# A change to a kernel

A Trainium2 kernel in raw Bass. Each change is traced through the code before it is run; then its result is given, and at the end why.

## The inputs

From the reference program:

~~~python
D_MODEL = 1024
BATCH = 1
SEQ = 256
DEPTH = 2
CHUNK = 64
N_MIXERS = 2
N_CONV_LAYERS = (DEPTH + 1) // 2
N_MLA_LAYERS = DEPTH // 2
CONV_WIDTH = 31
MLA_HEADS = 8
MLA_NOPE = 128
MLA_ROPE = 64
MLA_V = 128
MLA_Q_RANK = 384
MLA_KV_RANK = 256
ROPE_THETA = 10000.0
Q_BLOCK = 128
PEER_HEADS = 8
PEER_N_KEYS = 128
PEER_N_EXPERTS = PEER_N_KEYS * PEER_N_KEYS
PEER_D_QUERY = 256
PEER_TOPK = 16
PEER_TOKEN_BLOCK = 128
LN_EPS = 1e-5
RMS_EPS = 1e-6
DEEPNORM_ALPHA = (2 * DEPTH) ** 0.25
DEEPNORM_BETA = (8 * DEPTH) ** -0.25
kernel_name = 'hybrid_conv_mla_peer_deepnorm'
_drawn_inputs = setup_inputs
def setup_inputs(seed: int = 0) -> dict:
    key = jax.random.key(seed)
    ks = jax.random.split(key, 32)
    f32 = jnp.float32
    D, L, Lc, Lm = D_MODEL, DEPTH, N_CONV_LAYERS, N_MLA_LAYERS
    nrm = lambda k, shape, s: jax.random.normal(k, shape, f32) * s
    gain = lambda k, shape: 1.0 + 0.02 * jax.random.normal(k, shape, f32)
    x = jax.random.normal(ks[0], (BATCH, SEQ, D), f32)
    offsets = jax.random.randint(ks[1], (BATCH, 1), 0, 4096, dtype=jnp.int32)
    positions = offsets + jnp.arange(SEQ, dtype=jnp.int32)[None, :]
    return {
        'x': x,
        'positions': positions,
        'conv_w_in': nrm(ks[2], (Lc, D, 2 * D), D ** -0.5),
        'conv_b_in': nrm(ks[3], (Lc, 2 * D), 0.02),
        'conv_w_dw': nrm(ks[4], (Lc, CONV_WIDTH, D), CONV_WIDTH ** -0.5),
        'conv_b_dw': nrm(ks[5], (Lc, D), 0.02),
        'conv_ln_g': gain(ks[6], (Lc, D)),
        'conv_ln_b': nrm(ks[7], (Lc, D), 0.02),
        'conv_w_out': nrm(ks[8], (Lc, D, D), D ** -0.5 * DEEPNORM_BETA),
        'conv_b_out': nrm(ks[9], (Lc, D), 0.02),
        'mla_w_in': nrm(ks[10], (Lm, D, MLA_Q_RANK + MLA_KV_RANK + MLA_ROPE), D ** -0.5),
        'mla_q_norm': gain(ks[11], (Lm, MLA_Q_RANK)),
        'mla_kv_norm': gain(ks[12], (Lm, MLA_KV_RANK)),
        'mla_w_uq': nrm(ks[13], (Lm, MLA_Q_RANK, MLA_HEADS * (MLA_NOPE + MLA_ROPE)), MLA_Q_RANK ** -0.5),
        'mla_w_uk': nrm(ks[14], (Lm, MLA_KV_RANK, MLA_HEADS * MLA_NOPE), MLA_KV_RANK ** -0.5),
        'mla_w_uv': nrm(ks[15], (Lm, MLA_KV_RANK, MLA_HEADS * MLA_V), MLA_KV_RANK ** -0.5 * DEEPNORM_BETA),
        'mla_w_out': nrm(ks[16], (Lm, MLA_HEADS * MLA_V, D), (MLA_HEADS * MLA_V) ** -0.5 * DEEPNORM_BETA),
        'peer_w_q': nrm(ks[17], (L, D, PEER_HEADS * PEER_D_QUERY), D ** -0.5),
        'peer_sub_keys': nrm(ks[18], (L, 2, PEER_N_KEYS, PEER_D_QUERY // 2), (PEER_D_QUERY // 2) ** -0.5),
        'peer_u': nrm(ks[19], (L, PEER_N_EXPERTS, D), D ** -0.5),
        'peer_v': nrm(ks[20], (L, PEER_N_EXPERTS, D), DEEPNORM_BETA),
        'ln1_g': gain(ks[21], (L, D)),
        'ln1_b': nrm(ks[22], (L, D), 0.02),
        'ln2_g': gain(ks[23], (L, D)),
        'ln2_b': nrm(ks[24], (L, D), 0.02),
    }
def setup_inputs(seed=0):
    import zlib
    import numpy as np
    out = dict(_drawn_inputs(seed))
    spreads = {}
    factors = {'mla_q_norm': 8.0, 'mla_kv_norm': 8.0}
    for name, (base, spread) in spreads.items():
        noise = np.random.default_rng([zlib.crc32(name.encode()), seed]).standard_normal(out[name].shape)
        drawn = base * np.exp(spread * noise) if base else spread * noise
        out[name] = __import__('jax').numpy.asarray(drawn.astype(out[name].dtype))
    for name, factor in factors.items():
        out[name] = (out[name] * factor).astype(out[name].dtype)
    return out
~~~

## The kernel

This version passes the check below. Parts that the changes do not touch are left out, as marked.

~~~python
from contextlib import ExitStack
import concourse.bass as bass
from concourse import mybir
F32 = mybir.dt.float32
F32R = mybir.dt.float32r
F16 = mybir.dt.float16
I32 = mybir.dt.int32
U32 = mybir.dt.uint32
ACT = mybir.ActivationFunctionType
ALU = mybir.AluOpType
AX = mybir.AxisListType
P = 128
D = 1024
T = 256
HALVES = T // P
KD = D // P
DEPTH = 2
# ... lines 18 to 20 left out
TAPS = 31
# ... lines 22 to 35 left out
PER_GROUP = KD // GROUPS
# ... lines 37 to 43 left out
PH = 8
NKEYS = 128
TOPK = 16
# ... lines 47 to 64 stand in the diff
OUT_EARLY = (12, 15, 19)
# ... lines 66 to 73 stand in the diff
_g = 0
for _name, _n in STREAM:
# ... lines 76 to 79 left out
PROJECTED = {"wq0": KD}
# ... lines 81 to 83 left out
PARTS = 2
PART = KD // PARTS
# ... lines 86 to 88 left out
C_BIN, C_BDW, C_LNG, C_LNB, C_TAPS = 0, 2 * KD, 3 * KD, 4 * KD, 5 * KD
CONV_COLS = 5 * KD + KD * TAPS
M_FREQ = KQ + KKV
MLA_COLS = KQ + KKV + 1
# ... lines 93 to 99 stand in the diff
for _n, _room in enumerate((91, 99, 107, 44, 52)):
    far("conv_out", RING + _n, _room)
for _n, _room in enumerate((64, 75, 83, 0)):
    far("wq0", _n, _room)
U_FAR, U_FAR_FROM = (40, 48, 56), 9
for _layer in range(DEPTH):
    for _i in range(U_FAR_FROM, EARLY):
        _k = (_i - U_FAR_FROM) % (len(U_FAR) + RING)
# ... lines 108 to 121 stand in the diff
    far("wq1", _n, _room)
OUT_LOWS_POOL = [FIRST["conv_out"] + _n for _n in (1, 2, 3, 4, 5, 7)]
USED_BEFORE = {}
# ... lines 125 to 131 stand in the diff
    n = c - FIRST["v0"] if c < FIRST["mla_in"] else c - FIRST["v1"]
    return min(_g - 1, c + RING + max(0, n - GROW_FROM + 1) // GROW_EVERY)
# ... lines 134 to 140 stand in the diff
    first = bank_of(EARLY + 2 * pair)
    return slice(first, first + 2)
# ... lines 143 to 149 stand in the diff
        def sem(name):
            return ctx.enter_context(nc.semaphore(name))
# ... lines 152 to 158 stand in the diff
        xT_high, xT_low = xT[:, :, 0, :], xT[:, :, 1, :]
        cross = sb("cross", [P, 2, T])
        x = sb("x", [P, HALVES, D])
        aux = sb("aux", [P, 3 * D])
        ident = sb("ident", [P, P])
        ones = sb("ones", [P, P])
        index2 = sb("index2", [P, BATCHES, 2, BATCH, 2], F16)
        gate2 = sb("gate2", [P, BATCHES, 2, BATCH, 2], F16)
        iota16 = sb("iota16", [P, P], F16)
# ... lines 168 to 178 stand in the diff
        value_gate = room(52, KD * T).rearrange("p (k t) -> p k t", k=KD)
        padded = room(14, KD * ROW).rearrange("p (k t) -> p k t", k=KD)
        conv = room(24, KD * T).rearrange("p (k t) -> p k t", k=KD)
        rows_n = room(32, HALVES * D).rearrange("p (h n) -> p h n", h=HALVES)
# ... lines 183 to 198 left out
        gate_scaled = room(90, T)
# ... lines 200 to 208 left out
        chosen = aux[:, 16 * P:16 * P + 3 * T].rearrange("p (q t) -> p q t", q=3)
# ... lines 210 to 228 left out
        att_st = room(72, 64)
        uq_w = room(74, 12 * KQ * P).rearrange("p (j k c) -> p j k c", k=KQ, c=P)
# ... lines 231 to 239 stand in the diff
        first_landed = sem("first_half_block_landed")
        second_landed = sem("second_half_block_landed")
# ... lines 242 to 249 left out
        ln_in = [sem(f"ln_rows_in_{n}") for n in range(2 * DEPTH)]
# ... lines 251 to 255 left out
        a_high = sem("a_high_made")
        a_low = sem("a_low_made")
# ... lines 258 to 283 left out
        chosen_ok = sem("experts_chosen")
# ... lines 285 to 287 left out
        cross_ok = sem("cross_products_copied")
        sum_ok = sem("cross_products_added")
# ... lines 290 to 318 left out
        att_t = sem("attention_transposed")
        att_c = sem("attention_probsT")
# ... lines 321 to 326 stand in the diff
        def high_at(c):
            if c in FAR:
                return far_homes[:, FAR[c]:FAR[c] + 4, :].rearrange("p b t -> p (b t)")
# ... lines 330 to 334 left out
        def group_bank(h, g):
            bank = ((work[:, 0, :], y[:, 2, :], work[:, 1, :], y[:, 3, :]),
                    (work[:, 2, :], work[:, 0, :], work[:, 3, :], work[:, 1, :]))[h][g]
            return bank[:, 0:PER_GROUP * P].rearrange("p (k t) -> p k t", t=P)
        def row_bank(h, k):
            at = k % PART * P
# ... lines 341 to 343 left out
        def row_group(h, g):
            if g == GROUPS - 1:
                return y[:, 0, PER_GROUP * h * P:PER_GROUP * (h + 1) * P]
            at = PER_GROUP * g % PART * P
            return work[:, 2 * h + PER_GROUP * g // PART, at:at + PER_GROUP * P]
        def tap(k, w):
            at = C_TAPS + k * TAPS + w
            return conv_p[:, at:at + 1]
        def spread_gates(b):
            q = b % 2
# ... lines 354 to 364 stand in the diff
                sp.dma_start(raw[:, slot, :], src[c - FIRST[name]]).then_inc(landed[slot], 16)
            for part in range(X_PARTS):
                ks = slice(X_PART * part, X_PART * (part + 1))
                sp.dma_start(xT_in[:, ks, :], x_cols[:, ks, :]).then_inc(xT_in_ok[part], 16)
                if part < 2:
                    cols = slice(part * D // 2, (part + 1) * D // 2)
                    sp.dma_start(raw[:, 0, cols], blocks["conv_in"][0][:, cols]).then_inc(
                        (first_landed, landed[0])[part], 16)
            sp.wait_ge(first_landed, 16)
            for part, ready in ((0, second_landed), (1, landed[1])):
                cols = slice(part * D // 2, (part + 1) * D // 2)
                sp.dma_start(raw[:, 1, cols], blocks["conv_in"][1][:, cols]).then_inc(ready, 16)
            sp.wait_ge(landed[0], 16)
            load("conv_in", 2)
            sp.wait_ge(xT_in_ok[X_PARTS - 1], 16)
            sp.dma_start(conv_p, conv_par).then_inc(conv_par_in, 16)
# ... lines 381 to 388 stand in the diff
            for part in range(PARTS):
                cols = slice(part * D // PARTS, (part + 1) * D // PARTS)
                sp.wait_ge(x_ready[1], PARTS * (2 * DEPTH - 1) + part + 1)
# ... lines 392 to 398 stand in the diff
        @block.gpsimd
        def _(pool):
# ... lines 401 to 405 left out
            nc.gpsimd.memset(ident[:], 0.0).then_inc(pool_fill, 1)
# ... lines 407 to 413 left out
            pool.wait_ge(high_made, 1)
            nc.gpsimd.tensor_tensor(low[:, 0, right], raw[:, 0, right], high[:, 0, right].bitcast(F32),
                                    ALU.subtract).then_inc(low_made[0], 1)
            low_stage(3, FIRST["conv_out"] + 1)
            for w in range(2, TAPS):
# ... lines 419 to 422 left out
                nc.gpsimd.tensor_tensor(total, products[:, w - 2, :] if w < 4 else total, product,
                                        ALU.add).then_inc(pool_step, 1)
            pool.wait_ge(pool_step, TAPS - 2)
            nc.gpsimd.tensor_tensor(conv[:, POOL_CHUNK, :], pool_sums[:, 0, :], pool_sums[:, 1, :],
                                    ALU.add).then_inc(pool_conv, 1)
            for c in OUT_LOWS_POOL:
# ... lines 429 to 435 stand in the diff
                    nc.gpsimd.memset(k_masked, 0.0).then_inc(consts, 1)
# ... lines 437 to 439 left out
                    low_stage(FIRST["mla_out"] + RING, FIRST["wq1"] + LEAD["wq1"])
# ... lines 441 to 447 stand in the diff
                for c in (c0, c0 + 1):
                    wait_low(c)
# ... lines 450 to 471 stand in the diff
                        pe.wait_ge(emptied, c - BANKS + 1 - first + PROJECTED[name])
                elif name == "conv_in":
                    out_ = work[:, c % BANKS, 0:T]
                    if c >= BANKS:
                        chunk, gate = divmod(c - BANKS, 2)
                        pe.wait_ge(emptied if gate else glu_ok, chunk + 1)
                else:
                    out_ = work[:, c % RING, 0:T]
                    full = first + LEAD.get(name, 0)
                    if c >= full + RING:
                        pe.wait_ge(emptied, c - RING + 1 - full + PROJECTED[name])
                w_high, w_low = high_at(c), low_at(c)
                for k in range(KD):
# ... lines 485 to 490 left out
                    elif c in (0, 1) and k == PART:
# ... lines 492 to 498 stand in the diff
                        mm.then_inc(xT_free, 1)
                mm.then_inc(block_used, 1)
            def project_wide(name, c):
                full = FIRST[name] + LEAD[name]
                wait_low(c)
                if c >= full + RING:
                    pe.wait_ge(emptied, c - RING + 1 - full + PROJECTED[name])
                both = work[:, c % RING, :].rearrange("p (s t) -> p s t", s=2)
                w_high, w_low = high_at(c), low_at(c)
                for k in range(KD):
                    cols = slice(k * P, (k + 1) * P)
                    nc.tensor.matmul(both, w_high[:, cols], xT[:, k], start=(k == 0), stop=False)
                for k in range(KD):
                    cols = slice(k * P, (k + 1) * P)
                    mm = nc.tensor.matmul(both[:, 0, :], w_low[:, cols], xT_high[:, k, :],
                                          start=False, stop=(k == KD - 1))
                mm.then_inc(block_used, 1)
            def project(name, lo=0, hi=None, splits=None):
                first = FIRST[name]
                for c in range(first + lo, first + (hi or BLOCKS[name])):
                    project_block(name, c, splits if c == first else None)
            def lead(name, norm, h, blocks, width, out_, turn=False):
                rows = slice(h * P, (h + 1) * P)
                for m in blocks:
# ... lines 523 to 525 left out
                    w_high, w_low = high_at(c), low_at(c)
                    for n_in in range(D // width):
# ... lines 528 to 530 left out
                        cols = slice(n_in * width, (n_in + 1) * width)
# ... lines 532 to 535 left out
                    if h == HALVES - 1:
                        mm.then_inc(block_used, 1)
# ... lines 538 to 540 left out
            def turn_rows(dst, src, n):
                for j in range(n):
                    cols = slice(j * P, (j + 1) * P)
                    mm = nc.tensor.transpose(dst[:, cols], src[:, cols], ident[:])
                return mm
            def combine_block(a_slot, c, start, stop, halves=range(HALVES), sides=range(2)):
                w_high, w_low = high_at(c), low_at(c)
                for h in halves:
                    rows = slice(h * P, (h + 1) * P)
# ... lines 550 to 554 left out
                if HALVES - 1 in halves and 1 in sides:
# ... lines 556 to 561 stand in the diff
                    mm = part(n, (1,), (0,))
                mm.then_inc(y_left, 1)
                for i, n in enumerate(blocks):
# ... lines 565 to 567 left out
            def combine_tail(first, norm, wait_block, whole, wait_half=None):
                def part(n, halves, sides=range(2)):
                    return combine_block(n, first + n, whole and n == 0, n == TAIL - 1, halves, sides)
                for n in range(TAIL):
                    wait_block(first + n)
                    mm = part(n, (0,))
                mm.then_inc(y_half, 1)
                combine_second_half(part, norm, range(TAIL), TURN_AFTER[min(norm, 1)], wait_half)
# ... lines 576 to 645 left out
            for layer in range(DEPTH):
# ... lines 647 to 747 left out
                wq, norm = f"wq{layer}", 2 * layer
# ... lines 749 to 778 left out
                def spread(b):
                    before = batches_before(layer)
                    pe.wait_ge(hots_ok, before + b + 1)
                    if b >= 2:
                        pe.wait_ge(gated, before + b - 1)
                        pe.wait_ge(placed, before + b - 1)
                    q = b % 2
                    for t in range(BATCH):
                        cols = slice(t % 4 * NKEYS, (t % 4 + 1) * NKEYS)
# ... lines 788 to 794 left out
                for pair in range(PAIRS):
                    project_merged(layer, pair)
                    if pair in BATCH_OF:
                        spread(BATCH_OF[pair])
# ... lines 799 to 804 stand in the diff
                    wait_low(c)
                    pe.wait_ge(a_low, c + 1 - first + NKEYS * layer)
                for c in range(first, end_of[v] - TAIL):
                    wait_both(c)
                    combine_block((c - first) % KD, c, c == first, False)
                combine_tail(end_of[v] - TAIL, 2 * layer + 1, wait_both, False)
        @block.scalar
        def _(act):
            A = nc.scalar.activation
            def load_table(function, n):
                A(warm[:, n:n + 1], ones[:, 0:1], function)
            rounded = [0]
# ... lines 817 to 824 stand in the diff
            def highs_to(c):
                for n in range(rounded[0], c + 1):
                    make_high(n)
            def project(name, empty, first=0):
                g0 = FIRST[name]
                for c in range(g0 + first, end_of[name]):
                    act.wait_ge(block_used, c + 1)
                    highs_to(c + RING)
                    empty(c - g0, work[:, c % RING, 0:T])
            def ln_rows(n, rows=None):
                for r in rows or range(LN_ROWS[n]):
                    act.dma_start(aux[:, r * D:(r + 1) * D],
                                  ln_par[n, r:r + 1, :].to_broadcast([P, D])).then_inc(ln_in[n], 16)
            def std(n, h):
# ... lines 839 to 841 left out
                A(stats[:, 30 + h:31 + h], stats[:, 28 + h:29 + h], ACT.Sqrt).then_inc(std_ok, 1)
            def split_xT(n, h):
                for part in range(PARTS):
                    act.wait_ge(x_turned, PARTS * (HALVES * n + h) + part + 1)
                    A(xT_high[:, PART * part:PART * (part + 1), h * P:(h + 1) * P],
                      work[:, 2 * h + part, :].rearrange("p (k t) -> p k t", t=P),
                      ACT.Copy).then_inc(xT_hi_ok, 1)
# ... lines 849 to 942 left out
            for layer in range(DEPTH):
                if layer == 1:
# ... lines 945 to 975 left out
                    def exps(h):
                        act.wait_ge(att_m, h + 1)
                        for q in range(HALVES):
                            cols = slice(q * P, q * P + (q + 1) * P)
                            n = 4 * (h % 2) + q
                            mm = A(probs[:, h % 2, cols], probs[:, h % 2, cols], ACT.Exp,
                                   bias=att_st[:, n:n + 1], scale=SCALE,
                                   accum_out=att_st[:, 8 + n:9 + n])
# ... lines 984 to 1005 left out
                wq = f"wq{layer}"
                full = FIRST[wq] + LEAD[wq]
                norm_and_split(2 * layer, full + RING - 1)
                for h in range(HALVES):
                    if h == 0:
                        act.wait_ge(lead_mm, (1, 4)[layer])
                    else:
                        act.wait_ge(block_used, full)
                    A(lead_rows[:, h, :], y[:, 2 * h, :], ACT.Copy).then_inc(lead_copied, 1)
                for h in range(HALVES):
                    act.wait_ge(lead_turned, HALVES * layer + h + 1)
                    A(queryT[:, 0:LEAD[wq], h * P:(h + 1) * P],
                      y[:, 2 * h + 1, :].rearrange("p (j t) -> p j t", t=P), ACT.Copy).then_inc(lead_ok, 1)
                    if h == 0:
                        act.wait_ge(block_used, full + 1)
                        highs_to(full + RING)
                for c in range(full, end_of[wq]):
                    n = c - full
                    act.wait_ge(block_used, c + 1)
                    if n >= 2:
                        act.wait_ge(emptied, PROJECTED[wq] + n - 1)
                    A(cross[:, n % 2, :], work[:, c % RING, T:2 * T], ACT.Copy).then_inc(query_cross_ok, 1)
                    highs_to(c + RING)
                u0 = FIRST[f"u{layer}"]
                act.wait_ge(block_used, u0 + 1)
                make_high(u0 + RING)
                for n in range(HALVES * HP // 4):
                    act.wait_ge(score_mm, 8 * layer + n + 1)
# ... lines 1034 to 1055 stand in the diff
                        A(cand_v, cand_v, ACT.Exp).then_inc(expo_ok, 1)
                    gelu(n)
                    if n + 1 < EARLY:
                        act.wait_ge(block_used, u0 + n + 2)
                        highs_to(u0 + last_high_u(n + 1))
                act.wait_ge(chosen_ok, layer + 1)
                split_after(u0 + EARLY)
# ... lines 1063 to 1069 stand in the diff
                    act.wait_ge(block_used, n + 2)
                    copy_cross(pair)
                    if pair + 1 == PAIRS:
# ... lines 1073 to 1076 left out
                    if pair in BATCH_OF:
                        place(BATCH_OF[pair])
                    gelu_pair(pair)
                    if pair + 1 < PAIRS:
# ... lines 1081 to 1096 stand in the diff
                    for dst, src in ((pos_i, positions.to_broadcast([P, T])), (mla_p[:], mla_par)):
                        act.dma_start(dst, src).then_inc(mla_par_in, 16)
                act.wait_ge(emptied, PROJECTED[f"u{layer}"] + NKEYS)
                end = end_of[f"v{layer}"]
                for c in range(v0, end - TAIL):
                    if layer == 0 and c == v0 + TRIG_AT:
                        act.wait_ge(ang_ok, 1)
# ... lines 1104 to 1109 stand in the diff
                    a_hi(c + RING)
                    if c == end - TAIL - 1:
# ... lines 1112 to 1123 left out
        def _(dve):
            V = nc.vector
            count = [0]
            def step(ins):
                count[0] += 1
                ins.then_inc(v_step, 1)
                dve.wait_ge(v_step, count[0])
# ... lines 1131 to 1138 left out
            def layer_norm(n, h, end, bias_in=False, left=False):
                xs, ys = x[:, h, :], y[:, 2 * h:2 * h + 2, :].rearrange("p b n -> p (b n)")
                sides = [slice(m * D // 2, (m + 1) * D // 2) for m in range(2)]
                def add(cols):
# ... lines 1143 to 1273 left out
            def make_onehots(layer, b):
                q, before = b % 2, batches_before(layer)
                if b >= 2:
                    dve.wait_ge(spread_ok, before + b - 1)
# ... lines 1278 to 1291 left out
            def gate(layer, b):
                before = batches_before(layer)
# ... lines 1294 to 1330 stand in the diff
                    make_onehots(layer, b)
                    scale_onehots(layer, b)
                    low_stage(u0 + EARLY + b + 1, u0 + EARLY + b + 2)
                low_stage(u0 + EARLY + 3, u0 + EARLY + 4)
                for pair in range(PAIRS):
# ... lines 1336 to 1340 left out
                    make_low(dve, V, u0 + n + 4)
                    if b is not None:
                        gate(layer, b)
# ... lines 1344 to 1356 stand in the diff
                for n in range(1, RING):
                    a_lo(layer, n)
# ... lines 1359 to 1365 stand in the diff
                    if c == end - TAIL - 1:
                        for n in range(NKEYS - TAIL + RING, NKEYS):
                            a_lo(layer, n)
                    low_stage(done, last_high(c) + 1)
                    done = last_high(c) + 1
                low_stage(done, end)
                done = max(done, end)
# ... lines 1373 to 1642 left out
def kernel(x, positions, conv_w_in, conv_b_in, conv_w_dw, conv_b_dw, conv_ln_g, conv_ln_b,
# ... lines 1644 to 1649 left out
    arr = {k: np.asarray(v) for k, v in dict(
        x=x, positions=positions, conv_w_in=conv_w_in, conv_b_in=conv_b_in, conv_w_dw=conv_w_dw,
        conv_b_dw=conv_b_dw, conv_ln_g=conv_ln_g, conv_ln_b=conv_ln_b, conv_w_out=conv_w_out,
        conv_b_out=conv_b_out, mla_w_in=mla_w_in, mla_q_norm=mla_q_norm, mla_kv_norm=mla_kv_norm,
        mla_w_uq=mla_w_uq, mla_w_uk=mla_w_uk, mla_w_uv=mla_w_uv, mla_w_out=mla_w_out,
        peer_w_q=peer_w_q, peer_sub_keys=peer_sub_keys, peer_u=peer_u, peer_v=peer_v,
# ... lines 1656 to 1659 left out
    def moving(w):
        n = w.shape[1]
        rows = w.reshape(KD, P, n).transpose(1, 0, 2).reshape(P, KD * n // D, D)
# ... lines 1663 to 1700 left out
    ins = {
# ... lines 1702 to 1705 left out
        "diag": diag.reshape(P, len(PE_CHUNKS), TAPS * P),
        "mla_par": mla_par,
# ... lines 1708 to 1713 stand in the diff
        "mla_out": arr["mla_w_out"][0].reshape(KD, P, D),
        "wq": np.stack([queries_in(arr["peer_w_q"][n]) for n in range(DEPTH)]),
        "u": arr["peer_u"].reshape(DEPTH, experts // P, P, KD, P).transpose(0, 1, 4, 3, 2)
# ... lines 1717 to 1729 left out
~~~

## The check

Each version is built for the chip and then run in the instruction-level simulator with its race detector on. The run must end, and the outputs must be finite and agree with the reference within bounds. A version can fail by a data race, a semaphore race, a deadlock, NaN or inf, wrong values, a read of memory that it has not written, or a refusal by the build. The simulator fills memory that was never written with NaN and refuses most reads of bytes that still belong to an earlier tile.

## Change 1, to the kernel above

~~~diff
--- before.py
+++ after.py
@@ -47,18 +47,28 @@
 HP = 2 * PH
 LOWEST = -3.0e38
 RING = 3
+RAW = 3
 BANKS = 4
-EARLY = 35
+EARLY = 39
 PAIRS = (NKEYS - 1 - EARLY) // 2
-CHOSEN_AT = 33
-EXP_AT = 24
-PICK_LOWS = (27, 33)
+CHOSEN_AT = 37
+EXP_AT = 28
+PICK_LOWS = (31, 37)
 TALL, WIDE = 4, 4
 CANDS = TALL * TOPK + (TOPK - TALL) * WIDE
 BATCH = 8
-BATCHES = T // BATCH
+SIDE = 32
+DT = T - SIDE
+SIDE_AT = P - SIDE
+SIDE_GROUPS = P // SIDE
+SIDE_ROWS = PH * TOPK // SIDE_GROUPS
+SIDE_BUFS = 3
+SIDE_DOTS_AT = {2 + _d * 7 // 4: _d for _d in range(SIDE_ROWS)}
+SIDE_GELU_AT = 58
+SIDE_SUMS_AT = {60 + _d * 7 // 4: _d for _d in range(SIDE_ROWS)}
+BATCHES = DT // BATCH
 DENSE = 8
-PAIR_OF = [_b if _b < DENSE else DENSE + (_b - DENSE) * 3 // 2 for _b in range(BATCHES)]
+PAIR_OF = [_b if _b < DENSE else DENSE + (_b - DENSE) * 7 // 4 for _b in range(BATCHES)]
 BATCH_OF = {_pair: _b for _b, _pair in enumerate(PAIR_OF)}
 GATE_SCALE = 2.0 ** 15
 assert EARLY + 2 * PAIRS == NKEYS - 1 and PAIR_OF[-1] < PAIRS
@@ -66,8 +76,8 @@
 OUT_HIGHS = (3, 4, 5, 6, 7, 8, 8, 8)
 OUT_LAG, OUT_WHOLE, OUT_TURN = 2, 2, 3
 ANGLES_AT = (16, 24, 32, 40)
-TRIG_AT = 56
-WEIGHTS_AT = (94, 100, 106)
+TRIG_AT = 64
+WEIGHTS_AT = (107, 111, 115)
 STREAM = [("conv_in", 2 * KD), ("conv_out", KD), ("wq0", HP), ("u0", NKEYS), ("v0", NKEYS),
           ("mla_in", KQ + KKV + 1), ("mla_out", KD), ("wq1", HP), ("u1", NKEYS), ("v1", NKEYS)]
 FIRST, BLOCKS = {}, {}
@@ -93,7 +103,7 @@
 LN_ROWS = [3, 2, 2, 2]
 TAIL = 8
 TURN_AFTER = (4, 2)
-GROW_FROM, GROW_EVERY = 63, 8
+GROW_FROM, GROW_EVERY = 71, 8
 FAR = {}
 def far(name, n, slot):
     FAR[FIRST[name] + n] = slot
@@ -108,14 +118,11 @@
         if _k < len(U_FAR):
             far(f"u{_layer}", _i, U_FAR[_k])
 V_FAR = (0, 8, 16, 24, 32, 40, 48, 56)
-V_FAR_LATE = 64
 for _layer in range(DEPTH):
     for _i in range(GROW_FROM, NKEYS + (LEAD["mla_in"] if _layer == 0 else 0)):
-        _k = (_i - GROW_FROM) % (len(V_FAR) + RING + 1)
+        _k = (_i - GROW_FROM) % (len(V_FAR) + RING)
         if _k < len(V_FAR):
             far(f"v{_layer}", _i, V_FAR[_k])
-        elif _k == len(V_FAR) + RING:
-            far(f"v{_layer}", _i, V_FAR_LATE)
 for _n, _room in enumerate((74, 82, 90, 12, 100)):
     far("mla_out", RING + _n, _room)
 for _n, _room in enumerate((112, 120, 0, 20)):
@@ -125,7 +132,7 @@
 _last = {}
 for _c in range(_g):
     _home = ("far", FAR[_c]) if _c in FAR else _c % RING
-    if _home in _last and (_c not in FAR or _last[_home] >= _c - 2 * (len(V_FAR) + RING + 1)):
+    if _home in _last and (_c not in FAR or _last[_home] >= _c - 2 * (len(V_FAR) + RING)):
         USED_BEFORE[_c] = _last[_home] + 1
     _last[_home] = _c
 def last_high(c):
@@ -134,7 +141,7 @@
 def last_high_u(n):
     if n < PICK_LOWS[0] - RING:
         return n + RING + min(n // 6, RING)
-    return n + RING + (2 if n < 26 else 1 if n < 31 else 0)
+    return n + RING + (2 if n < 30 else 1 if n < 35 else 0)
 def bank_of(n):
     return (n + RING) % BANKS
 def pair_banks(pair):
@@ -143,7 +150,7 @@
 def gated_tokens(pair):
     return BATCH * sum(p <= pair for p in PAIR_OF)
 def program(nc, x_rows, x_cols, positions, conv_par, diag, mla_par, ln_par, keys, w_uq, w_uk, w_uv,
-            blocks, out):
+            u_rows, blocks, out):
     with ExitStack() as ctx:
         def sb(name, shape, dtype=F32):
             return ctx.enter_context(nc.sbuf_tensor(name, shape, dtype))
@@ -152,7 +159,7 @@
         big_at = -(-nc.sbuf_base // 32) * 32
         big = sb("big", [P, NKEYS, T])
         far_homes = nc.alloc_sbuf_tensor_at("far_homes", [P, NKEYS, T], F32R, offset=big_at)
-        raw = sb("raw", [P, RING, D])
+        raw = sb("raw", [P, RAW, D])
         high = sb("high", [P, RING, D], F32R)
         low = sb("low", [P, RING, D], F32R)
         xT = sb("xT", [P, KD, 2, T], F32R)
@@ -168,11 +175,20 @@
         warm = sb("warm", [P, 4])
         stats = sb("stats", [P, 64])
         mla_p = sb("mla_p", [P, MLA_COLS])
+        picks = sb("picks", [P, 2, SIDE_ROWS])
+        side_hid = sb("side_hid", [P, SIDE_ROWS])
         work = ctx.enter_context(nc.psum_tensor("work", [P, 4, 512], F32))
         y = ctx.enter_context(nc.psum_tensor("y", [P, 4, 512], F32))
         def room(slot, width, dtype=None):
             flat = big[:].rearrange("p b t -> p (b t)")[:, slot * T:slot * T + width]
             return flat if dtype is None else flat.bitcast(dtype)
+        hid = room(0, NKEYS * DT).rearrange("p (b t) -> p b t", t=DT)
+        side_x = room(112, D)
+        side_sum = side_x
+        side_rows = [room(116 + 4 * n, D) for n in range(SIDE_BUFS)]
+        own_picks = room(127, 2 * P).rearrange("p (s k) -> p s k", s=2)
+        pick_ids = picks[:, 0, :].bitcast(I32)
+        selector = cross[:, 0, 0:P]
         iota = room(126, P)
         xT_in = room(0, KD * T).rearrange("p (k t) -> p k t", k=KD)
         conv_p = room(8, CONV_COLS)
@@ -231,9 +247,9 @@
         uk_w = room(92, HEADS * KKV * P).rearrange("p (j k c) -> p j k c", k=KKV, c=P)
         uv_w = room(100, KKV * D).rearrange("p (k n) -> p k n", n=D)
         k_masked = room(108, 2 * T).rearrange("p (q t) -> p q t", q=2)
-        landed = [sem(f"block_landed_{s}") for s in range(RING)]
+        landed = [sem(f"block_landed_{s}") for s in range(RAW)]
         high_made = sem("high_made")
-        low_made = [sem(f"low_made_{s}") for s in range(RING)]
+        low_made = [sem(f"low_made_{s}") for s in range(RAW)]
         block_used = sem("block_used")
         emptied = sem("emptied")
         xT_in_ok = [sem(f"xT_input_in_{part}") for part in range(X_PARTS)]
@@ -321,6 +337,15 @@
         att_o = sem("attention_out")
         att_h = sem("attention_out_high")
         att_l = sem("attention_out_low")
+        own_picked = sem("side_choice_copied")
+        picks_in = sem("side_choice_in")
+        side_x_in = sem("side_tokens_in")
+        side_in = [sem(f"side_rows_in_{n}") for n in range(SIDE_BUFS)]
+        side_used = sem("side_rows_used")
+        side_gelu = sem("side_hidden_made")
+        side_fill = sem("selector_cleared")
+        selector_ok = sem("selector_made")
+        side_zero = sem("side_columns_cleared")
         out_ok = sem("output_stored")
         def batches_before(layer):
             return layer * BATCHES
@@ -354,11 +379,12 @@
             return y[:, 2 * q:2 * q + 2, :].rearrange("p u n -> p (u n)").rearrange(
                 "p (t e) -> p e t", e=NKEYS)
         end_of = {name: FIRST[name] + BLOCKS[name] for name in FIRST}
+        v_rows = blocks["v"].rearrange("l b p n -> (l b p) n")
         block = ctx.enter_context(nc.Block())
         @block.sync
         def _(sp):
             def load(name, c):
-                slot = c % RING
+                slot = c % RAW
                 src = blocks[name[:-1] if name[-1] in "01" else name]
                 if name[-1] in "01":
                     src = src[int(name[-1])]
@@ -381,8 +407,9 @@
             sp.wait_ge(first_low, 1)
             for name, _ in STREAM:
                 for c in range(max(FIRST[name], RING), end_of[name]):
-                    sp.wait_ge(high_made, c - RING + 1)
-                    sp.wait_ge(low_made[c % RING], c // RING)
+                    if c >= RAW:
+                        sp.wait_ge(high_made, c - RAW + 1)
+                        sp.wait_ge(low_made[c % RAW], c // RAW)
                     load(name, c)
             sp.wait_ge(x_ready[0], 2 * DEPTH)
             sp.dma_start(out[0], x[:, 0, :]).then_inc(out_ok, 16)
@@ -392,7 +419,7 @@
                 sp.dma_start(out[1][:, cols], x[:, 1, cols]).then_inc(out_ok, 16)
             sp.wait_ge(out_ok, 16 * (1 + PARTS))
         def make_low(eng, ops, c):
-            slot = c % RING
+            slot = c % RAW
             eng.wait_ge(high_made, c + 1)
             ops.tensor_tensor(low_at(c), raw[:, slot, :], high_at(c).bitcast(F32),
                               ALU.subtract).then_inc(low_made[slot], 1)
@@ -429,7 +456,39 @@
                 make_low(pool, nc.gpsimd, c)
             for layer in range(DEPTH):
                 u0 = FIRST[f"u{layer}"]
+                pool.wait_ge(block_used, end_of[f"wq{layer}"])
+                nc.gpsimd.memset(xT[:, :, :, DT:T].bitcast(F32), 0.0).then_inc(side_zero, 1)
                 low_stage(u0 + RING, u0 + PICK_LOWS[0])
+                pool.wait_ge(own_picked, layer + 1)
+                for g in range(SIDE_GROUPS):
+                    at = slice(SIDE * g, SIDE * (g + 1))
+                    nc.gpsimd.dma_start(picks[at], own_picks[SIDE_AT:P, :, SIDE_ROWS * g:SIDE_ROWS * (g + 1)]
+                                        ).then_inc(picks_in, 16)
+                    nc.gpsimd.dma_start(side_x[at], x[SIDE_AT:P, 1, :]).then_inc(side_x_in, 16)
+                for pair in range(PAIRS - 2):
+                    make_low(pool, nc.gpsimd, u0 + EARLY + 2 * pair + 5)
+                pool.wait_ge(picks_in, 16 * SIDE_GROUPS * (layer + 1))
+                def gather(n):
+                    before = 2 * SIDE_ROWS * layer + n
+                    if before >= SIDE_BUFS:
+                        pool.wait_ge(side_used, before - SIDE_BUFS + 1)
+                    rows, at = (u_rows, n) if n < SIDE_ROWS else (v_rows, n - SIDE_ROWS)
+                    nc.gpsimd.indirect_dma_start(
+                        out=side_rows[before % SIDE_BUFS], out_offset=None, in_=rows,
+                        in_offset=bass.IndirectOffsetOnAxis(ap=pick_ids[:, at:at + 1], axis=0),
+                        element_offset=layer * NKEYS * NKEYS * D
+                    ).then_inc(side_in[before % SIDE_BUFS], 16)
+                for n in range(SIDE_BUFS):
+                    gather(n)
+                pool.wait_ge(emptied, PROJECTED[f"u{layer}"] + NKEYS)
+                nc.gpsimd.memset(selector, 0.0).then_inc(side_fill, 1)
+                pool.wait_ge(side_fill, layer + 1)
+                for g in range(SIDE_GROUPS):
+                    at = slice(SIDE * g, SIDE * (g + 1))
+                    last = nc.gpsimd.tensor_copy(selector[at, SIDE_AT:P], ident[at, at])
+                last.then_inc(selector_ok, 1)
+                for n in range(SIDE_BUFS, 2 * SIDE_ROWS):
+                    gather(n)
                 if layer == 0:
                     pool.wait_ge(block_used, end_of["mla_in"])
                     nc.gpsimd.memset(mask, 0.0).then_inc(pool_fill, 1)
@@ -441,7 +500,7 @@
         @block.tensor
         def _(pe):
             def wait_low(c):
-                pe.wait_ge(low_made[c % RING], c // RING + 1)
+                pe.wait_ge(low_made[c % RAW], c // RAW + 1)
             def project_merged(layer, pair):
                 first = FIRST[f"u{layer}"]
                 c0 = first + EARLY + 2 * pair
@@ -450,22 +509,23 @@
                     if c == c0:
                         pe.wait_ge(emptied, PROJECTED[f"u{layer}"] + c - first - 2)
                     bank = bank_of(c - first)
-                    both = work[:, bank, :].rearrange("p (s t) -> p s t", s=2)
+                    both = work[:, bank, 0:2 * DT].rearrange("p (s t) -> p s t", s=2)
                     w_high, w_low = high_at(c), low_at(c)
                     for k in range(KD):
                         cols = slice(k * P, (k + 1) * P)
-                        nc.tensor.matmul(both, w_high[:, cols], xT[:, k], start=(k == 0), stop=False)
+                        nc.tensor.matmul(both, w_high[:, cols], xT[:, k, :, 0:DT], start=(k == 0), stop=False)
                     for k in range(KD):
                         cols = slice(k * P, (k + 1) * P)
-                        mm = nc.tensor.matmul(both[:, 0, :], w_low[:, cols], xT_high[:, k, :],
+                        mm = nc.tensor.matmul(both[:, 0, :], w_low[:, cols], xT_high[:, k, 0:DT],
                                               start=False, stop=(k == KD - 1))
                     mm.then_inc(block_used, 1)
             def project_block(name, c, splits=None, release=False):
                 first = FIRST[name]
+                tokens = DT if name[0] == "u" else T
                 if c > 1:
                     wait_low(c)
                 if name[0] == "u":
-                    out_ = work[:, bank_of(c - first), 0:T]
+                    out_ = work[:, bank_of(c - first), 0:DT]
                     if c == first + NKEYS - 1:
                         pe.wait_ge(emptied, PROJECTED[name] + c - first - 2)
                     elif c >= first + BANKS:
@@ -492,7 +552,7 @@
                         wait_low(c)
                     cols = slice(k * P, (k + 1) * P)
                     for n, (w, m) in enumerate(((w_high, xT_high), (w_high, xT_low), (w_low, xT_high))):
-                        mm = nc.tensor.matmul(out_, w[:, cols], m[:, k, :],
+                        mm = nc.tensor.matmul(out_, w[:, cols], m[:, k, 0:tokens],
                                               start=(k == 0 and n == 0),
                                               stop=(k == KD - 1 and n == 2))
                     if release and k == RING - 1:
@@ -556,6 +616,12 @@
                     mm.then_inc(block_used, 1)
                 return mm
             def combine_second_half(part, norm, blocks, turn_after, wait_block=None):
+                if norm % 2 == 1:
+                    pe.wait_ge(selector_ok, norm // 2 + 1)
+                    pe.wait_ge(side_used, 2 * SIDE_ROWS * (norm // 2 + 1))
+                    for m in range(2):
+                        nc.tensor.matmul(y[:, 2 + m, :], selector, side_sum[:, m * 512:(m + 1) * 512],
+                                         start=False, stop=False)
                 for n in blocks:
                     if wait_block is not None:
                         wait_block(n)
@@ -799,6 +865,7 @@
                 project_block(f"u{layer}", FIRST[f"u{layer}"] + NKEYS - 1, release=True)
                 pe.wait_ge(gated, batches_before(layer + 1))
                 pe.wait_ge(placed, batches_before(layer + 1))
+                pe.wait_ge(side_zero, layer + 1)
                 v = f"v{layer}"
                 first = FIRST[v]
                 def wait_both(c):
@@ -817,8 +884,8 @@
             def make_high(c):
                 assert c == rounded[0]
                 rounded[0] += 1
-                slot = c % RING
-                act.wait_ge(landed[slot], 16 * (c // RING + 1))
+                slot = c % RAW
+                act.wait_ge(landed[slot], 16 * (c // RAW + 1))
                 if c in USED_BEFORE:
                     act.wait_ge(block_used, USED_BEFORE[c])
                 A(high_at(c), raw[:, slot, :], ACT.Copy).then_inc(high_made, 1)
@@ -1034,22 +1101,22 @@
                     A(scores[:, 4 * n:4 * n + 4, :].rearrange("p j n -> p (j n)"), y[:, n % 4, :],
                       ACT.Copy).then_inc(score_ok, 1)
                 def gelu(n):
-                    A(big[:, n, :], work[:, bank_of(n), 0:T], ACT.Gelu).then_inc(emptied, 1)
+                    A(hid[:, n, :], work[:, bank_of(n), 0:DT], ACT.Gelu).then_inc(emptied, 1)
                 def gelu_pair(pair):
                     n, here = EARLY + 2 * pair, gated_tokens(pair)
                     banks = work[:, pair_banks(pair)]
                     act.wait_ge(sum_ok, PAIRS * layer + pair + 1)
-                    if here < T:
-                        A(big[:, n:n + 2, here:T], banks[:, :, here:T], ACT.Gelu)
+                    if here < DT:
+                        A(hid[:, n:n + 2, here:DT], banks[:, :, here:DT], ACT.Gelu)
                     A(banks[:, :, 0:here], banks[:, :, 0:here], ACT.Gelu).then_inc(late_ok, 1)
                 def copy_cross(pair):
-                    A(cross[:], work[:, pair_banks(pair), T:2 * T], ACT.Copy).then_inc(cross_ok, 1)
+                    A(cross[:, :, 0:DT], work[:, pair_banks(pair), DT:2 * DT], ACT.Copy).then_inc(cross_ok, 1)
                 def split_after(c):
                     act.wait_ge(block_used, c + 1)
                     make_high(c + RING)
                 v0 = FIRST[f"v{layer}"]
                 def a_hi(c):
-                    A(xT_high[:, (c - v0) % KD, :], big[:, c - v0, :], ACT.Copy).then_inc(a_high, 1)
+                    A(xT_high[:, (c - v0) % KD, 0:DT], hid[:, c - v0, :], ACT.Copy).then_inc(a_high, 1)
                 for n in range(EARLY):
                     if n == EXP_AT:
                         act.wait_ge(expo_in, layer + 1)
@@ -1063,7 +1130,7 @@
                 def place(b):
                     done = EARLY + 2 * PAIR_OF[b]
                     act.wait_ge(spread_ok, batches_before(layer) + b + 1)
-                    A(big[:, done:, b * BATCH:(b + 1) * BATCH], spread_gates(b)[:, done:, :],
+                    A(hid[:, done:, b * BATCH:(b + 1) * BATCH], spread_gates(b)[:, done:, :],
                       ACT.Copy, scale=1.0 / GATE_SCALE).then_inc(placed, 1)
                 for pair in range(PAIRS):
                     n = u0 + EARLY + 2 * pair
@@ -1081,16 +1148,16 @@
                         split_after(n + 2)
                 def mla_weights(n):
                     js = slice(4 * n, 4 * n + 4)
-                    act.wait_ge(a_low, 74 + 18)
+                    act.wait_ge(a_low, 106)
                     act.dma_start(uq_w[:, js], w_uq[:, js]).then_inc(w_uq_in, 16)
                 def key_weights():
-                    act.wait_ge(a_low, 100 + 8)
+                    act.wait_ge(a_low, 124)
                     act.dma_start(uk_w, w_uk).then_inc(w_ukv_in, 16)
                     act.dma_start(uv_w, w_uv).then_inc(w_ukv_in, 16)
                 for c in range(v0 + 1, v0 + RING):
                     a_hi(c)
                 split_after(u0 + NKEYS - 1)
-                last = work[:, bank_of(NKEYS - 1), 0:T]
+                last = work[:, bank_of(NKEYS - 1), 0:DT]
                 A(last, last, ACT.Gelu).then_inc(late_ok, 1)
                 ln_rows(2 * layer + 1)
                 if layer == 0:
@@ -1104,6 +1171,9 @@
                         A(sinT[0:P // 2], angle[0:P // 2], ACT.Sin)
                         A(sinT[P // 2:P], angle[P // 2:P], ACT.Sin, scale=-1.0)
                         A(cosT, turns, ACT.Sin).then_inc(trig_ok, 1)
+                    if c == v0 + SIDE_GELU_AT:
+                        act.wait_ge(side_used, SIDE_ROWS * (2 * layer + 1))
+                        A(side_hid[:], side_hid[:], ACT.Gelu).then_inc(side_gelu, 1)
                     if layer == 0 and c - v0 in WEIGHTS_AT:
                         mla_weights(WEIGHTS_AT.index(c - v0))
                     act.wait_ge(block_used, c + 1)
@@ -1294,37 +1364,42 @@
                 done = EARLY + 2 * PAIR_OF[b]
                 dve.wait_ge(placed, before + b + 1)
                 dve.wait_ge(emptied, PROJECTED[f"u{layer}"] + done)
-                hid = big[:, 0:done, b * BATCH:(b + 1) * BATCH]
-                V.scalar_tensor_tensor(hid, spread_gates(b)[:, 0:done, :], 1.0 / GATE_SCALE, hid,
+                here = hid[:, 0:done, b * BATCH:(b + 1) * BATCH]
+                V.scalar_tensor_tensor(here, spread_gates(b)[:, 0:done, :], 1.0 / GATE_SCALE, here,
                                        ALU.mult, ALU.mult).then_inc(gated, 1)
             def add_cross(layer, pair):
                 dve.wait_ge(cross_ok, PAIRS * layer + pair + 1)
-                sums = work[:, pair_banks(pair), 0:T]
-                V.tensor_tensor(sums, sums, cross[:], ALU.add).then_inc(sum_ok, 1)
+                sums = work[:, pair_banks(pair), 0:DT]
+                V.tensor_tensor(sums, sums, cross[:, :, 0:DT], ALU.add).then_inc(sum_ok, 1)
             def late(layer, pair):
                 n, here = EARLY + 2 * pair, gated_tokens(pair)
                 dve.wait_ge(late_ok, (PAIRS + 1) * layer + pair + 1)
                 dve.wait_ge(placed, batches_before(layer) + here // BATCH)
-                V.tensor_tensor(big[:, n:n + 2, 0:here], work[:, pair_banks(pair), 0:here],
-                                big[:, n:n + 2, 0:here], ALU.mult).then_inc(emptied, 2)
+                V.tensor_tensor(hid[:, n:n + 2, 0:here], work[:, pair_banks(pair), 0:here],
+                                hid[:, n:n + 2, 0:here], ALU.mult).then_inc(emptied, 2)
             def late_last(layer):
                 n = NKEYS - 1
                 dve.wait_ge(late_ok, (PAIRS + 1) * (layer + 1))
                 dve.wait_ge(placed, batches_before(layer + 1))
-                V.tensor_tensor(big[:, n, :], work[:, bank_of(n), 0:T], big[:, n, :],
+                V.tensor_tensor(hid[:, n, :], work[:, bank_of(n), 0:DT], hid[:, n, :],
                                 ALU.mult).then_inc(emptied, 1)
             def gate_blocks(layer):
                 u0 = FIRST[f"u{layer}"]
+                dve.wait_ge(chosen_ok, layer + 1)
+                mine = slice(SIDE_AT, P)
+                V.scalar_tensor_tensor(own_picks[mine, 0, :].bitcast(I32), chosen[mine, 0, P:T], float(NKEYS),
+                                       chosen[mine, 1, P:T], ALU.mult, ALU.add)
+                V.tensor_copy(own_picks[mine, 1, :], chosen[mine, 2, P:T]).then_inc(own_picked, 1)
                 low_stage(u0 + PICK_LOWS[1], u0 + CHOSEN_AT + 3)
                 dve.wait_ge(chosen_mm, layer + 1)
                 twice = [P, BATCHES, BATCH, 2]
                 def by_batch(ap):
                     return ap.rearrange("p (b t) -> p b t", t=BATCH).unsqueeze(3).to_broadcast(twice)
-                step(V.tensor_scalar(gate_scaled, y[:, 1, 0:T], GATE_SCALE, None, ALU.mult))
-                V.tensor_copy(gate2[:, :, 1], by_batch(gate_scaled))
+                step(V.tensor_scalar(gate_scaled[:, 0:DT], y[:, 1, 0:DT], GATE_SCALE, None, ALU.mult))
+                V.tensor_copy(gate2[:, :, 1], by_batch(gate_scaled[:, 0:DT]))
                 for s in range(2):
-                    step(V.tensor_copy(index2[:, :, s], by_batch(y[:, 0, s * T:(s + 1) * T])))
-                step(V.tensor_tensor(gate2[:, :, 0], by_batch(gate_scaled), gate2[:, :, 1],
+                    step(V.tensor_copy(index2[:, :, s], by_batch(y[:, 0, s * T:s * T + DT])))
+                step(V.tensor_tensor(gate2[:, :, 0], by_batch(gate_scaled[:, 0:DT]), gate2[:, :, 1],
                                      ALU.subtract))
                 low_stage(u0 + CHOSEN_AT + 3, u0 + EARLY + 1)
                 for b in range(2):
@@ -1344,13 +1419,13 @@
                     late(layer, pair)
                     if more:
                         make_onehots(layer, b + 2)
-                    if pair + 1 < PAIRS:
+                    if pair == PAIRS - 2:
                         make_low(dve, V, u0 + n + 5)
                     if more:
                         scale_onehots(layer, b + 2)
             def a_lo(layer, n):
                 dve.wait_ge(a_high, n + NKEYS * layer + 1)
-                V.tensor_tensor(xT_low[:, n % KD, :], big[:, n, :], xT_high[:, n % KD, :].bitcast(F32),
+                V.tensor_tensor(xT_low[:, n % KD, 0:DT], hid[:, n, :], xT_high[:, n % KD, 0:DT].bitcast(F32),
                                 ALU.subtract).then_inc(a_low, 1)
             def combine(layer):
                 v0, end = FIRST[f"v{layer}"], end_of[f"v{layer}"]
@@ -1359,7 +1434,34 @@
                 make_low(dve, V, v0 + RING - 1)
                 late_last(layer)
                 done = v0 + RING
+                before = 2 * SIDE_ROWS * layer
+                def rows_of(n):
+                    dve.wait_ge(side_in[n % SIDE_BUFS], 16 * (n // SIDE_BUFS + 1))
+                    return side_rows[n % SIDE_BUFS]
+                def side_dot(d):
+                    rows = rows_of(before + d)
+                    if d == 0:
+                        dve.wait_ge(side_x_in, 16 * SIDE_GROUPS * (layer + 1))
+                    V.scalar_tensor_tensor(rows, rows, 1.0, side_x, ALU.mult, ALU.mult,
+                                           accum_out=side_hid[:, d:d + 1]).then_inc(side_used, 1)
+                def side_weighted(d):
+                    n = before + SIDE_ROWS + d
+                    weight = side_hid[:, d:d + 1]
+                    if d == 0:
+                        dve.wait_ge(side_gelu, layer + 1)
+                        step(V.tensor_tensor(side_hid[:], side_hid[:], picks[:, 1, :], ALU.mult))
+                    rows = rows_of(n)
+                    dve.wait_ge(side_used, n)
+                    if d == 0:
+                        V.tensor_scalar(side_sum, rows, weight, None, ALU.mult).then_inc(side_used, 1)
+                    else:
+                        V.scalar_tensor_tensor(side_sum, rows, weight, side_sum, ALU.mult,
+                                               ALU.add).then_inc(side_used, 1)
                 for c in range(v0, end - TAIL):
+                    if c - v0 in SIDE_DOTS_AT:
+                        side_dot(SIDE_DOTS_AT[c - v0])
+                    if c - v0 in SIDE_SUMS_AT:
+                        side_weighted(SIDE_SUMS_AT[c - v0])
                     if layer == 0 and c - v0 + RING in ANGLES_AT:
                         angles(ANGLES_AT.index(c - v0 + RING))
                     a_lo(layer, c - v0 + RING)
@@ -1708,6 +1810,7 @@
         "ln_par": ln_par,
         "keys": arr["peer_sub_keys"].transpose(0, 3, 1, 2),
         "w_uq": w_uq, "w_uk": w_uk, "w_uv": w_uv,
+        "u_rows": arr["peer_u"].reshape(DEPTH * NKEYS * NKEYS, D),
         "conv_in": conv_in,
         "conv_out": arr["conv_w_out"][0].reshape(KD, P, D),
         "mla_in": mla_in,
~~~

### Trace

1. Hunks in order.
 - Constants: RAW=3; EARLY=39, PAIRS=(127-39)//2=44; DT=224; SIDE_AT=96; SIDE_GROUPS=4; SIDE_ROWS=32; BATCHES=28; new PAIR_OF, TRIG_AT, WEIGHTS_AT, GROW_FROM=71. V_FAR_LATE goes, so the far period is 11.
 - Buffers: `picks`, `side_hid`; `hid`, `side_x`, `side_rows`, `own_picks` and `selector` are views of `big` and `cross`. Eleven semaphores.
 - Pool: memset of xT's last 32 columns, plain DMAs, half of the late u lows, gathers, selector.
 - PE: u on 224 tokens, two selector matmuls into y banks 2 and 3.
 - ACT: narrowed reads and writes, new DMA thresholds, a Gelu on `side_hid`.
 - DVE: `own_picks`, narrowed gating, `side_dot`, `side_weighted`.
 - Host: `u_rows`.

2. Layout of `big`. `hid` has 128*224=28672 columns, which is exactly 112 slots of 256. `side_x` is slots 112-115; `side_rows` are 116-119, 120-123 and 124-127. `own_picks` is slot 127, inside `side_rows[2]`. Early blocks 0..38 end at column 8736, below 35*256=8960, so they do not pass the old early boundary and stay below U_FAR at slot 40. `gate_scaled` at slot 90 lies in later hid blocks, but `place(0)` needs spread 0, which needs the onehots made after `gate_scaled` was read. New SBUF is 256+128 bytes, against 256 saved in each of `index2` and `gate2`: no growth.

3. Does a v far home overwrite unread hid? Slot 56 with its eight slots ends at column 16384, inside block 73. It first takes v block 78. `last_high(75)` is 78, so ACT makes it at n=75, after `act.wait_ge(block_used, c + 1)`; PE used block 75 only after a_low 76. Blocks to 73 are read. The lead at n=119 is 3+49//8=9, and `make_high` waits for `block_used` at `USED_BEFORE`, so no home is rewritten before its earlier block is used.

4. MLA weights: `uq_w` ends at slot 92, column 23552, inside block 105; `a_low` 106 covers it. `uv_w` ends at slot 108, column 27648, inside block 123; 124 covers it. At n=107 ACT has already issued a_hi through 109, so the 106 wait can be met. The call place of `key_weights` is left out. Its 124 needs a_hi(123), which the ordinary loop does not reach until n=120, past its end; the final block group supplies it. This ordering is unseen.

5. Early u stream. `last_high_u` at 27 gives 33, whose far home was block 27's: the preceding wait says block 27 is used. At 34 it gives 38, whose near home was 32's; at 36 it gives 39, needing 36; at 38, 41, needing 38. Each is met. DVE makes 37..39, then 40, 41 and 42; `low_stage(u0+40, u0+40)` is empty.

6. Late u lows. DVE makes 43+2*pair; Pool makes 44+2*pair for pairs 0..41, up to 126; DVE at pair 42 makes 127 and 128, at pair 43 makes 129. Nothing is missed or doubled. Two engines now increment one `low_made` slot: can c+3's increment satisfy the wait for c? `make_low` of c+3 waits for its high, which waits for block c to be used, and PE used c only after `wait_low(c)`. The increments are ordered, and no semaphore race follows.

7. u matmuls: output `work[:, bank, 0:448]` as 2x224 matches `xT[:, k, :, 0:DT]`; 448 fp32 fit a bank. The cross half is at 224:448, copied and added with equal shapes. PAIR_OF[27]=8+133//4=41, under 44.

8. Side columns. Pool clears `xT[:, :, :, DT:T]` after `block_used` reaches the end of wq; u reads 0:224 only. a_hi and a_lo write 0:224, disjoint, and PE takes `pe.wait_ge(side_zero, layer + 1)` before v. So rows 96..127 of y half 1 get zero from the dense path. The memset goes through an F32 view of an F32R tensor; zero is the same in both, and the Trainium skill does not say that such a writer is refused.

9. Choice. `chosen[96:128, q, 128:256]` is taken as tokens 224..255 by 128 picks; index is first*128+second, matching the reshape of u into 128 blocks of 128. Both DVE inputs start at partition 96, so no quadrant mismatch. DMA g sends columns 32g..32g+31 to partitions 32g..: all 128 partitions of `picks` and `side_x` are written. `picks_in` is waited at 64, then 128, the full count of four DMAs, which the Trainium skill's DMA page requires. Only afterwards may a gather into buffer 2 overwrite `own_picks`.

10. Gathers. n=0..2 go at once; n=3 waits side_used 1; n=63 waits 61. Layer 1 starts at 64 in buffer 1 and waits 62. DVE waits `side_in[n % 3]` at 16*(n//3+1), and a buffer's next gather is issued only after its user finished, so one semaphore never has two gathers in flight. Layer 1's indices get `element_offset` 16384*1024, one layer of rows; `v_rows` has the same order. The builder's treatment of that argument is unseen.

11. DVE side work: dots at 2..56, sums at 60..114, all before 120. The Gelu at ACT n=58 waits side_used 32 or 96. Could this lock? Dot 31 stands at DVE's n=56, before a_lo(59), needing only work ACT did by n=56. No cycle. `side_sum` overwrites `side_x` only at sum 0, after `dve.wait_ge(side_used, n)` with n=32, when all dots are complete. DVE reads `picks[:, 1]` with no own wait, but the first gather was issued after `picks_in`, and its `side_in` carries that order. That `accum_out` here is a sum is not stated by the Trainium skill.

12. Selector. It aliases `cross`; Pool waits `emptied` for all 128 blocks, after DVE's last `add_cross`. `side_fill` orders memset before the four copies, and the Pool copies start at 0, 32, 64 and 96 without touching PSUM. The result has selector[32g+j, 96+j]=1, so PE adds the four groups into rows 96..127. PE waits `selector_ok` and side_used 64 or 128. `start=False` is right: c==first opened those y banks, and the call is for odd norms only. N=512 is legal. Layer 1's query copy into `cross` follows later PE block counts.

13. Do other tenants meet slots 112-127? In the passing layout hid blocks 112..127 filled them from the first place to the end of v, so nothing else lived there then. Before that, `own_picks` is written only after chosen_ok. wq1's far slots 112 and 120 lie between the layers: made after layer 0's combine, used before layer 1's choice. Tenants named in the left-out lines for the v tail remain unseen.

14. Weighing: no printed line gives a fault. The riskiest new access is the gather into slot 124-127 over `own_picks`, closed by `pool.wait_ge(picks_in, 16 * SIDE_GROUPS * (layer + 1))`. What remains open is builder behaviour (F32R memset, `element_offset`, `accum_out`) and the place of `key_weights`. The forecast is a pass.

Verdict before the run: it passes the check (chance of passing: 72 in 100).

### Result

The version failed with a data race.

~~~text
RaceCondition: Serialization hazard (Pool instruction with Q7 core 2 reading SBUF partitions 32-47 then Pool instruction with Q7 core 0 reading SBUF partitions 32-47): the earlier instruction completes at semaphore $205 >= 16 and engine Pool has only waited for $205 >= 0 when the current instruction issues; two Q7 cores both reading, or both writing, the same 16 SBUF partitions at the same time can corrupt data and hang the Pool engine (seen on trn2 hardware). Make the Pool engine wait for the earlier instruction's completion before it issues the current one.
Earlier instruction:
I-2105 :  PL DMACopy out=[dt.float32@big_set+29696:[[32768, 128], [1, 1024]]] in=[dt.float32@u_rows_set:[[1024, 32768], [1, 1024]], dt.int32@picks_set:[[64, 128], [1, 1]], R[Pool_last_index_2103]] queue=qPoolDynamic mode=Copy oob_is_err=True cce_op=AluOpType.bypass single_packet=False ant_dge_precooked=False  update:S[side_rows_in_0]+=16
Current instruction:
I-2116 :  PL TensorCopy out=[dt.float32@cross_set+16480:[[512, 32], [1, 32]]] in=[dt.float32@ident_set+4128:[[128, 32], [1, 32]]] 
~~~

## Trying a fix

The earlier instruction, I-2105, is `gather(0)` of layer 0: it writes slot 116, reads `picks` by index, and adds 16 to `side_rows_in_0`, semaphore $205. Q7 core 2 reads partitions 32-47 for it. The current I-2116 is the selector copy at g=1: element 4128 of `ident` is partition 32, column 32. Cores count from the operand's start, so core 0 reads partitions 32-47. Pool waited on `picks_in`, `emptied` and `side_fill`, never on `side_in`. The change's `tensor_copy(selector[at, SIDE_AT:P], ident[at, at])` sets it off; step 12 treated the starts as harmless. Pool must await all three first gathers before copying. The slip recurs in reverse: `gather(3)` follows copies that nobody on Pool awaits. Waiting there too, with every copy counted, keeps the first gathers early; moving them would not.

~~~diff
--- before.py
+++ after.py
@@ -484,8 +484,11 @@
                 nc.gpsimd.memset(selector, 0.0).then_inc(side_fill, 1)
                 pool.wait_ge(side_fill, layer + 1)
+                for n in range(SIDE_BUFS):
+                    before = 2 * SIDE_ROWS * layer + n
+                    pool.wait_ge(side_in[before % SIDE_BUFS], 16 * (before // SIDE_BUFS + 1))
                 for g in range(SIDE_GROUPS):
                     at = slice(SIDE * g, SIDE * (g + 1))
-                    last = nc.gpsimd.tensor_copy(selector[at, SIDE_AT:P], ident[at, at])
-                last.then_inc(selector_ok, 1)
+                    nc.gpsimd.tensor_copy(selector[at, SIDE_AT:P], ident[at, at]).then_inc(selector_ok, 1)
+                pool.wait_ge(selector_ok, SIDE_GROUPS * (layer + 1))
                 for n in range(SIDE_BUFS, 2 * SIDE_ROWS):
                     gather(n)
@@ -618,5 +621,5 @@
             def combine_second_half(part, norm, blocks, turn_after, wait_block=None):
                 if norm % 2 == 1:
-                    pe.wait_ge(selector_ok, norm // 2 + 1)
+                    pe.wait_ge(selector_ok, SIDE_GROUPS * (norm // 2 + 1))
                     pe.wait_ge(side_used, 2 * SIDE_ROWS * (norm // 2 + 1))
                     for m in range(2):
~~~

The three waits ask for 16 each in layer 0. In layer 1, gathers 64, 65 and 66 use buffers 1, 2 and 0, and each count is 352. Those gathers are already issued, so no cycle arises. `selector_ok` reaches 4 and 8, which Pool and PE both await. Earlier Pool lows are ordered through `emptied`. The risk is a second fault further on, in side sums, the selector matmuls or left-out Pool lines, since the run stopped here. Chance of passing: 66 in 100.

The patched version passed the check.

The pass confirms the cause. The patched version was not run on a chip. The patch cures the fault, at the price of the overlap between the first gathers and the copies and between the copies and `gather(3)`; no run tested that second wait alone. "each count is 352" is false: gather 66 asks for 16 * (66 // 3 + 1) = 368.

## Why change 1 failed

Two Q7 cores must not both read the same 16 partitions at once, even in different tensors; the message states this. The Trainium skill's GPSIMD page adds that consecutive Pool instructions are no barrier between cores. Before the change, the printed Pool code issued no indirect DMA that such a copy could meet. The message reports the hazard as seen on trn2, though this kernel was not run there.

The trace in hindsight. Step 12 reached the failing instruction and closed it with "the Pool copies start at 0, 32, 64 and 96 without touching PSUM". It checked the memset order and PSUM access, but did not ask which Q7 core serves each partition when the operand starts at 32, 64 or 96.

Step 10 counted `side_in` correctly for buffer reuse, but that wait is DVE's. Listing Pool's own waits between the first three gathers and `nc.gpsimd.tensor_copy(selector[at, SIDE_AT:P], ident[at, at])` gives `emptied` and `side_fill`, so the gathers may be open when the copies issue.

Step 14's "no printed line gives a fault" is therefore false, and the access it called riskiest, the overwrite of `own_picks`, was guarded. The builder questions it left open, `element_offset`, the F32R memset and `accum_out`, stand unchanged in the patched version, which passed the check.

To carry over. When a change puts a Pool compute instruction before or after another Pool instruction, an indirect DMA issued from Pool included, and their operands may start at different partitions, work out which Q7 core reads or writes each group of 16 partitions in both. Where two different cores both read or both write one group, look for a Pool wait or an explicit Pool drain that covers the earlier instruction's completion before the later one issues, even if the tensors differ.
